# A change to a kernel

A Trainium2 kernel in raw Bass. Each change is traced through the code before it is run; then its result is given, and at the end why.

## The inputs

From the reference program:

~~~python
D_MODEL = 1024
BATCH = 1
SEQ = 512
DEPTH = 2
HEAD_DIM = 64
N_HEADS_A = 8
N_HEADS_B = 8
WIDTH_A = N_HEADS_A * HEAD_DIM
WIDTH_B = N_HEADS_B * HEAD_DIM
DILATED_CONFIGS = ((128, 1), (512, 4), (2048, 16))
SEG = 128
Q_BLOCK = 128
RET_HEADS = 4
RET_QK_DIM = D_MODEL // RET_HEADS
RET_V_DIM = 2 * D_MODEL // RET_HEADS
RET_CHUNK = 128
MLP_HIDDEN = 4 * D_MODEL
RMS_EPS = 1e-6
GN_EPS = 1e-6
EVEN_IN = 3 * WIDTH_A + 3 * WIDTH_B + N_HEADS_B
ODD_IN = 6 * D_MODEL
N_EVEN = (DEPTH + 1) // 2
N_ODD = DEPTH // 2
kernel_name = "hybrid_dilated_fox_retention_trunk"
_drawn_inputs = setup_inputs
def setup_inputs(seed: int = 0) -> dict:
    key = jax.random.key(seed)
    ks = jax.random.split(key, 12)
    f32 = jnp.float32
    out_scale = (2.0 * DEPTH) ** -0.5
    def dense(k, shape, fan_in, scale=1.0):
        return jax.random.normal(k, shape, f32) * (scale * fan_in ** -0.5)
    return {
        "x": jax.random.normal(ks[0], (BATCH, SEQ, D_MODEL), f32),
        "norm_mix_g": 1.0 + 0.02 * jax.random.normal(ks[1], (DEPTH, D_MODEL), f32),
        "norm_ffn_g": 1.0 + 0.02 * jax.random.normal(ks[2], (DEPTH, D_MODEL), f32),
        "even_w_in": dense(ks[3], (N_EVEN, D_MODEL, EVEN_IN), D_MODEL),
        "even_b_f": 2.0 + 0.5 * jax.random.normal(ks[4], (N_EVEN, N_HEADS_B), f32),
        "even_w_out": dense(ks[5], (N_EVEN, WIDTH_A + WIDTH_B, D_MODEL), WIDTH_A + WIDTH_B, out_scale),
        "odd_w_in": dense(ks[6], (N_ODD, D_MODEL, ODD_IN), D_MODEL),
        "odd_w_out": dense(ks[7], (N_ODD, 2 * D_MODEL, D_MODEL), 2 * D_MODEL, out_scale),
        "ffn_w_in": dense(ks[8], (DEPTH, D_MODEL, MLP_HIDDEN), D_MODEL),
        "ffn_w_out": dense(ks[9], (DEPTH, MLP_HIDDEN, D_MODEL), MLP_HIDDEN, out_scale),
        "final_g": 1.0 + 0.02 * jax.random.normal(ks[10], (D_MODEL,), f32),
    }
def setup_inputs(seed=0):
    import zlib
    import numpy as np
    out = dict(_drawn_inputs(seed))
    spreads = {}
    factors = {'norm_mix_g': 3.677, 'norm_ffn_g': 3.289, 'final_g': 2.927}
    for name, (base, spread) in spreads.items():
        noise = np.random.default_rng([zlib.crc32(name.encode()), seed]).standard_normal(out[name].shape)
        drawn = base * np.exp(spread * noise) if base else spread * noise
        out[name] = jnp.asarray(drawn.astype(out[name].dtype))
    for name, factor in factors.items():
        out[name] = (out[name] * factor).astype(out[name].dtype)
    return out
~~~

## The kernel

This version passes the check below. Parts that the changes do not touch are left out, as marked.

~~~python
from contextlib import ExitStack
import numpy as np
import concourse.bass as bass
from concourse import mybir
F32 = mybir.dt.float32
F32R = mybir.dt.float32r
BF16 = mybir.dt.bfloat16
F16 = mybir.dt.float16
ALU = mybir.AluOpType
ACT = mybir.ActivationFunctionType
P = 128
S = 512
# ... lines 13 to 77 left out
def load_tile(key):
    return TILES[key[:2]][loads_of(*key[:2]).index(key[2])]
# ... lines 80 to 109 left out
def use_done(use, t=1):
# ... lines 111 to 114 left out
def split_count(kind, n, part, half):
    if kind == "qk" and n:
        i = QK_VALUES.index(part)
# ... lines 118 to 130 left out
def out_added(p, i, t=1):
    return 14 * p + OUT_ADDS[p].index((i, t)) + 1
# ... lines 133 to 195 left out
def landed_count(h):
    return OWN.index(h) + 1 if h in OWN else h + 1 - sum(own < h for own in OWN)
# ... lines 198 to 203 left out
def trunk(nc, x_in, norm_mix_g, norm_ffn_g, even_w_in, even_b_f, even_w_out, odd_w_in, odd_w_out,
# ... lines 205 to 213 left out
    with ExitStack() as ctx:
# ... lines 215 to 310 left out
        def panel_part(s, a, k):
            return w_slots[PAIRS[s][k // 4]][:, a, k % 4, :]
        def panel_quarter(s, a, c):
            return w_slots[PAIRS[s][c // 2]][:, a, 2 * (c % 2):2 * (c % 2) + 2, :]
        def w_flat(slot, a, half):
            return w_slots[slot][:, a].rearrange("p k n -> p (k n)")[:, 1024 * half:1024 * half + 1024]
        def residual_part(i, t):
            rows, cols = PRODUCTS[i][4]
            return x[:, 2 * rows + t, 512 * cols:512 * cols + 512]
        def out_part_of(i, t):
            rows, cols = PRODUCTS[i][4]
            return x[:, 2 * (1 - rows) + t, 512 * cols:512 * cols + 512]
        def hidden_part(j, b, tokens):
            return hf[:, 4 * j + 2 * b:4 * j + 2 * b + 2, tokens]
        def used(use):
            kind, n, part = USES[use]
            if kind == "qk" and n == 0:
                return (qa_done, 1) if part == 0 else (qk_done, 4)
            return p_done, use_done(use)
        def f32_block(norm, i, b):
            tile = token_tile(norm, i)
            if norm in (2, 3):
                return a_blocks("odd")[f"{tile // 2 + 1}{b + 1}"][:, :, P * (tile % 2):P * (tile % 2) + P]
            return hf[:, 4 * b:4 * b + 4, P * tile:P * tile + P]
        def pair_of(first, b):
            return bank[first + b][:, :].rearrange("p (k n) -> p k n", k=2)
        rq_parts = arena_q[:, 4096:8192].rearrange("p (a w k n) -> p a w k n", a=2, w=2, k=2)
        qf = arena[:, 6144:8192].rearrange("p (w k n) -> p w k n", w=2, k=2)
        QK_SUMS = {h: {"X": (2, 3), "Y": 0, "Z": 1} if h == 2 else {"X": (0, 1), "Y": 2, "Z": 3} for h in range(1, RH)}
        att_parts = arena_q[:, 8192:10752].rearrange("p (a n) -> p a n", a=2)
        att_tmp = arena[:, 0:1024].rearrange("p (s n) -> p s n", s=2)
        y_sb = arena[:, 0:2048].rearrange("p (t n) -> p t n", t=TT)
        decay = (arena[:, 2048:2560], gain[:, 0:512])
        y_even = arena[:, 2048:4096].rearrange("p (k n) -> p k n", k=4)
        y_odd = arena[:, 8192:10240].rearrange("p (k n) -> p k n", k=4)
        third_tmp = arena[:, 0:1024].rearrange("p (k n) -> p k n", k=4)
        out_ring = [[arena_q[:, o:o + 1024].rearrange("p (k n) -> p k n", k=4) for o in parts]
                    for parts in ((5120, 7168), (4096, 6144), (0, 1024))]
# ... lines 349 to 354 stand in the diff
        high_banks = ctx.enter_context(nc.psum_tensor("banks4", [P, 2048], F32))
        bank = [low_banks[i // 2][:, 512 * (i % 2):512 * (i % 2) + 512] for i in range(4)]
        bank += [high_banks[:, 512 * i:512 * i + 512] for i in range(4)]
        pv = high_banks[:, 512:1536]
        def wide_part(i, b, cols):
# ... lines 360 to 365 stand in the diff
            return parts_f if h >= 8 and h % 2 == 0 else parts_r
        def turned_of(h):
            return turned_own[OWN.index(h)] if h in OWN else turned_main
        def landed(h, u):
            return (p_own if h in OWN else p_landed)[TURN_OF[u]], 16 * landed_count(h)
        def hi_of(h, u):
            return parts_of(h)[:, UNIT_AT[u]:UNIT_AT[u] + P * UNIT_BLOCKS[u]]
        def lo_of(h, u):
            o = UNIT_AT[u] + P * UNIT_BLOCKS[u]
            return parts_of(h)[:, o:o + P * UNIT_BLOCKS[u]]
        raw_landed = [sem(f"raw_landed{c}") for c in range(4)]
        hi_split = sem("hi_split")
        lo_split = sem("lo_split")
        job_done = sem("job_done")
        aev = sem("aev")
        lev = sem("lev")
        last_query = sem("last_query")
        dev = sem("dev")
        x_landed = [sem(f"x_landed{t}") for t in range(TT)]
        ident_landed = sem("ident_landed")
        const_landed = sem("const_landed")
        wf_landed = sem("wf_landed")
        gain_landed = sem("gain_landed")
        first_gain = sem("first_gain")
        decay_landed = [sem(f"decay_landed{n}") for n in range(2)]
        mask_made = sem("mask_made")
        half_made = sem("half_made")
        half_square = sem("half_square")
        last_part = sem("last_part")
        base_added = sem("base_added")
        last_added = sem("last_added")
        half_scaled = sem("half_scaled")
        first_done = sem("first_done")
        tile_scaled = sem("tile_scaled")
        last_half = sem("last_half")
        sum_joined = sem("sum_joined")
        zeros_made = sem("zeros_made")
        gain_turned = sem("gain_turned")
# ... lines 404 to 474 left out
        rs_done = sem("rs_done")
        att_prod = sem("att_prod")
# ... lines 477 to 635 left out
        def _(pe):
# ... lines 637 to 652 left out
            def first_stage(g, i):
# ... lines 654 to 657 left out
                if g % CHUNKS == 0:
                    if op in (S1, S4, S2, S3):
                        pe.wait_ge(hs_lo, 4 * (norm - 1) + (S1, S4, S2, S3).index(op) + 1)
                    else:
                        pe.wait_ge(hT_lo, ht_count(norm, *{A11: (1, 0), A12: (1, 1), A22: (3, 1)}[op]))
                for b in range(2):
# ... lines 664 to 691 left out
                    for m in range(2):
# ... lines 693 to 696 left out
                        for k in range(4):
# ... lines 698 to 701 left out
                            for n, (p, q) in enumerate(PASSES):
                                c = P * (2 * b + m)
                                mm = pe.matmul(bank[first + b][:, 256 * m:256 * m + 256],
                                               w_slots[use_slot(use)][:, p, k, c:c + P], h_ops[:, H_BLOCK[op], q, k, :],
                                               start=(i < 3 and m == 0 and k == 0 and n == 0),
                                               stop=(k == 3 and n == 2), skip_group_check=True)
                    mm.then_inc(p_done, 1)
            def wide_first_stage(g, i):
                use = first_use(g, i)
                op, value = FIRST[i]
                for b in range(2):
# ... lines 713 to 726 left out
                    for m in range(2):
                        dst = bank[wide_bank(i, b) + m]
                        c = P * (2 * b + m)
                        for k in range(4):
                            if b == 0 and m == 0 and k % 2 == 0:
                                pe.wait_ge(m_lo, 2 * use + k // 2 + 1)
                            if i in WIDE:
                                pe.matmul(dst.rearrange("p (q n) -> p q n", q=2), w_slots[use_slot(use)][:, 0, k, c:c + P],
                                          h_ops[:, H_BLOCK[op], :, k, :],
                                          start=(i < 3 and k == 0), stop=(k == 3), skip_group_check=True)
                                mm = pe.matmul(dst[:, 0:256], w_slots[use_slot(use)][:, 1, k, c:c + P],
                                               h_ops[:, H_BLOCK[op], 0, k, :],
                                               start=False, stop=(k == 3), skip_group_check=True)
                            else:
                                for n, (p, q) in enumerate(PASSES):
                                    mm = pe.matmul(dst[:, 0:256], w_slots[use_slot(use)][:, p, k, c:c + P],
                                                   h_ops[:, H_BLOCK[op], q, k, :],
                                                   start=(i == 0 and k == 0 and n == 0), stop=(k == 3 and n == 2),
                                                   skip_group_check=True)
                    mm.then_inc(p_done, 1)
            def second_stage(g, i, t, turned=None):
# ... lines 748 to 759 left out
                for k in range(4):
# ... lines 761 to 769 left out
                    for n, (a, b) in enumerate(PASSES):
                        mm = pe.matmul(bank[first + t][:, :], a_ring[a_slot(g, i)][:, a, k, P * t:P * t + P],
                                       w_slots[use_slot(use)][:, b, k, :],
                                       start=(starts and k == 0 and n == 0), stop=(k == 3 and n == 2), skip_group_check=True)
# ... lines 774 to 833 left out
            def gather_values(h):
# ... lines 835 to 837 left out
                for u in range(3):
                    pe.wait_ge(*landed(h, u))
                    block = UNIT_AT[u]
                    for tb in UNITS[u]:
                        for s in range(tb + 1):
# ... lines 843 to 845 left out
                            pe.matmul(pv[:, 256 * tb:256 * tb + 3 * HD], hi, v_parts[:, s, h % 8, :],
                                      start=(s == 0), stop=False, skip_group_check=True)
                            mm = pe.matmul(pv[:, 256 * tb + HD:256 * tb + 3 * HD], lo, v_parts[:, s, h % 8, HD:3 * HD],
                                           start=False, stop=(s == tb), skip_group_check=True)
# ... lines 850 to 948 left out
            def attention(h, g, v, pair, n):
# ... lines 950 to 952 left out
                if n in at and h is not None:
                    scores_unit(h, at.index(n))
# ... lines 955 to 984 left out
            def qk_part(h, q, part, tokens, waits):
                use = USE["qk", h, part]
                first = QK_BANK[q]
                for k in range(4):
                    if waits:
                        w_ready(use, k)
                    for i, (a, b) in enumerate(PASSES):
# ... lines 992 to 996 left out
                        mm = pe.matmul(dst, stat, mov, start=(part == 0 and k == 0 and i == 0 and tokens in (None, 1)),
                                       stop=(part == 1 and k == 3 and i == 2), skip_group_check=True)
# ... lines 999 to 1012 left out
                pe.wait_ge(hT_lo, HT_BASE[2] + 8)
                for q in range(4):
                    mm = qk_part(0, q, 0, 0, False)
                    if q == 3:
                        mm.then_inc(qa_done, 1)
                    mm = qk_part(0, q, 1, 0, False)
                    mm.then_inc(qk_done, 1)
            def r_qk(h):
                for i, (op, value, to) in enumerate(QK_ORDER):
                    use = USE["qk", h, i // 2]
                    for m in range(2):
                        if i == 0 and h == 2:
                            pe.wait_ge(o_added, out_added(0, 3, m))
                        elif i == 0:
                            pe.wait_ge(vg_copied[2], 2 * (h - 1) + m + 1)
                        elif i < 3 and h == 2:
                            pe.wait_ge(o_added, out_added(0, 6, 2 - i))
                        elif i < 3:
                            pe.wait_ge(v_lo, 4 * (h - 1) + (4 if i == 1 else 3))
                        elif i == 3:
                            pe.wait_ge(qk_copied[0], 2 * (h - 1) + m + 1)
                        elif i == 4:
                            pe.wait_ge(qk_copied[1], h)
                        elif i == 5:
                            pe.wait_ge(qk_copied[2], 2 * (h - 1) + m + 1)
                        else:
                            pe.wait_ge(qk_summed, 4 * (h - 1) + 3 + m)
                        if m == 0:
                            pe.wait_ge(m_lo, split_count("qk", h, value, 1))
                        if to == "X":
                            dst = bank[QK_SUMS[h]["X"][m]][:, 0:256]
                        else:
                            dst = bank[QK_SUMS[h][to]][:, 256 * m:256 * m + 256]
                        starts = i < 3 and (to == "X" or m == 0)
                        c = 256 * (i % 2) + P * m
                        for k in range(4):
                            for n, (p, q) in enumerate(PASSES):
                                mm = pe.matmul(dst, w_slots[use_slot(use)][:, p, k, c:c + P], h_ops[:, H_BLOCK[op], q, k, :],
                                               start=(starts and k == 0 and n == 0), stop=(k == 3 and n == 2),
# ... lines 1052 to 1068 stand in the diff
                use = USE["vg", h, value]
                first = (2, 4, 0, 0, 2, 2, 2)[i]
                if h == 0 and op in (S1, S4, S2, S3):
                    pe.wait_ge(hs_lo, 4 + (S1, S4, S2, S3).index(op) + 1)
                for b in tiles:
                    if i == 0 and h == 0:
                        pe.wait_ge(qk_lo, b + 1)
                    elif i == 0:
                        pe.wait_ge(qk_lo, QK_LO_BASE[h] + (4 + b if h == 2 else 2))
                    elif i == 1 and h == 0:
                        pe.wait_ge(h_copied, 16)
                    elif i == 1 and h == 2:
                        pe.wait_ge(o_added, out_added(0, 2, b))
                    elif i == 1:
                        pe.wait_ge(y_copied, 4 * (h - 1) + b + 1)
                    elif i == 2:
                        pe.wait_ge(att_prod, 4 * h + 4)
                    elif i == 3:
                        pe.wait_ge(vg_copied[1], 2 * h + b + 1)
                    elif i == 4:
                        pe.wait_ge(vg_copied[0], 2 * h + b + 1)
                    elif i > 4:
                        pe.wait_ge(vg_summed, 6 * h + 2 * (i - 4) + b + 1)
                    for k in range(4):
                        if b == 0:
                            w_ready(use, k)
                        for n, (p, q) in enumerate(PASSES):
                            mm = pe.matmul(bank[first + b][:, :], h_ops[:, H_BLOCK[op], p, k, P * b:P * b + P],
                                           w_slots[use_slot(use)][:, q, k, :],
                                           start=(i < 3 and k == 0 and n == 0), stop=(k == 3 and n == 2),
                                           skip_group_check=True)
                    mm.then_inc(p_done, 1)
            def r_values(h, t):
                pe.wait_ge(att_ready, 4 * h + t + 1)
                if h % 2 and t >= 2:
                    pe.wait_ge(y_copied, 4 * (h - 1) + t + 1)
                for s in range(t + 1):
                    pe.wait_ge(v_lo, 4 * h + s + 1)
                    o = ATT_OFF[s] + P * (t - s)
# ... lines 1108 to 1124 left out
            def out_product(p, i, t):
# ... lines 1126 to 1138 left out
                for m, (k, n) in enumerate(order):
# ... lines 1140 to 1155 left out
                    mm = pe.matmul(bank[first + t][:, :], operand[:, k, P * t:P * t + P],
                                   w_slots[use_slot(use)][:, b, k, :],
                                   start=(starts and m == 0), stop=(m == 11), skip_group_check=True)
# ... lines 1159 to 1185 left out
        def _(act):
            def split(n, c, slot, first_job=None):
                if first_job is not None:
                    act.wait_ge(job_done, first_job)
                act.wait_ge(raw_landed[c], 32 * n + 32)
                nc.scalar.activation(panel_quarter(slot, 0, c), raw[:, c], ACT.Copy).then_inc(hi_split, 1)
# ... lines 1192 to 1232 left out
            def scaled_half(t):
                act.wait_ge(half_scaled, t - 1)
                act.wait_ge(rstd_ready, 16 + t + 1)
                half = xn_last[:, t - 2, 512:D]
                nc.scalar.activation(half, half, ACT.Copy, scale=rstd[:, t:t + 1]).then_inc(tile_scaled if t == 2 else last_half, 1)
# ... lines 1238 to 1259 left out
            def h_sum_hi(norm, op):
                act.wait_ge(s_made, sums_of(norm) + (S1, S2, S4, S3).index(op) + 1)
# ... lines 1262 to 1278 left out
            def qk_value_hi(n, value):
                i = QK_VALUES.index(value)
# ... lines 1281 to 1329 left out
            def operand_hi(g, i):
# ... lines 1331 to 1337 left out
                else:
                    act.wait_ge(s_made, sums_of(2 * (g // CHUNKS) + 1) + 4 * (g % CHUNKS + 1) + (S1, S2, S4, S3).index(op) + 1)
                nc.scalar.activation(a_ring[a_slot(g, i)][:, 0], a_source(1, op), ACT.Copy).then_inc(a_hi, 1)
            def mlp(g):
# ... lines 1342 to 1372 left out
                    part_copy(g, 2, 1)
                    w_hi_both(stage, 6)
                w_hi_both(stage + 1, 0)
                relu(g, 1)
                square(g, 1)
                relu(g, 2)
                square(g, 2)
                operand_hi(g, 0)
                operand_hi(g, 1)
                w_hi(stage + 1, 1, 0)
                relu_last(g, 0)
                w_hi(stage + 1, 1, 1)
                relu_last(g, 1)
                square(g, 3)
                operand_hi(g, 2)
                w_hi_both(stage + 1, 2)
                for i in range(3, 7):
                    operand_hi(g, i)
                    w_hi_both(stage + 1, i)
                if not last:
                    w_hi_both(stage + 2, 0)
                    w_hi_both(stage + 2, 1)
                elif g < CHUNKS:
                    use_hi_both(("qk", 0, 0))
                    square_sum(2, 0)
                    square_sum(2, 1)
                    use_hi(("qk", 0, 1), 0)
                    h_parts(2, 0)
                    h_parts(2, 1)
                    use_hi(("qk", 0, 1), 1)
                    square_sum(2, 2)
                    square_sum(2, 3)
                    h_parts(2, 2)
                    h_parts(2, 3)
                else:
                    square_sum(4, 0)
                    square_sum(4, 1)
                    half_sum(2)
# ... lines 1411 to 1418 stand in the diff
            def norm_tiles(norm):
                stage = 2 * CHUNKS * (norm // 2)
                if norm == 1:
                    square_sum(norm, 0)
                    square_sum(norm, 1)
                h_parts(norm, 0)
                if norm == 1:
                    square_sum(norm, 2)
                    h_parts(norm, 1)
                    square_sum(norm, 3)
                    w_hi_both(stage, 1)
                    w_hi(stage, 2, 0)
                else:
                    h_parts(norm, 1)
                    square_sum(norm, 2)
                    w_hi_both(stage, 1)
                    square_sum(norm, 3)
                    w_hi(stage, 2, 0)
                h_parts(norm, 2)
                turned_hi(norm, 2, 1)
                if norm == 3:
                    w_hi(stage, 2, 1)
                h_parts(norm, 3)
                if norm == 1:
                    w_hi(stage, 2, 1)
                turned_hi(norm, 3, 1)
            act.dma_start(ident[:, :], c_ident).then_inc(ident_landed, 16)
# ... lines 1446 to 1453 stand in the diff
            split(0, 3, 1)
            hT_parts(0, 1)
            square_sum(0, 2)
            square_sum(0, 3)
            hT_parts(0, 2)
            hT_parts(0, 3)
            act.wait_ge(wf_landed, 16)
            nc.scalar.activation(wf_stack[:, :, 0:32].rearrange("p k (a n) -> p k a n", a=4),
                                 wf.rearrange("p k (a n) -> p k a n", a=1).to_broadcast([P, KT, 4, NFOX]),
                                 ACT.Copy).then_inc(wf_hi, 1)
            def exps(h, tbs):
                for tb in tbs:
                    c = ORDER.index(tb)
                    act.wait_ge(logit_ready, 4 * h + c + 1)
                    n = P * (tb + 1)
                    v = prob[:, h % 2, OFF[tb]:OFF[tb] + n]
                    pair, k = h // 2, 2 * tb + h % 2
                    nc.scalar.activation(v, v, ACT.Exp, bias=negmax[:, h % 2, c:c + 1], scale=-1.0,
                                         accum_out=den[:, pair % 2, k:k + 1]).then_inc(prob_ready, 1)
            def output_hi(pair):
                act.wait_ge(oT_done, pair + 1)
                nc.scalar.activation(oT[0][:, pair, :], bank[7][:, :], ACT.Copy, scale=P_SCALE ** -1).then_inc(oT_hi, 1)
            def parts_hi(g, u):
                act.wait_ge(prob_ready, 4 * g + (1, 2, 4)[u])
                if same_parts_before(g) is not None:
                    act.wait_ge(*landed(same_parts_before(g), u))
                o, n = OFF[UNITS[u][0]], P * UNIT_BLOCKS[u]
                nc.scalar.activation(hi_of(g, u), prob[:, g % 2, o:o + n], ACT.Copy, scale=P_SCALE).then_inc(p_hi, 1)
            def step(h, g, v, pair, next_split=None):
                for u in range(3):
                    if g is not None:
                        parts_hi(g, u)
                if h is not None:
                    exps(h, UNITS[0])
                if next_split is not None:
                    split_for(next_split)
                if h is not None:
                    exps(h, UNITS[1])
# ... lines 1492 to 1495 left out
            def split_for(j):
                n = (j - 1) // 4 if j > GATE_JOB else 0
                q = j - e_first_job(n)
                split(n + 1, q, n % 2, e_first_job(n) if q == 0 else None)
# ... lines 1500 to 1571 left out
            def qk_part_hi(h, part):
                act.wait_ge(qk_summed, 4 * (h - 1) + (1, 2, 4)[part])
                w, tokens = ((0, LOW), (1, LOW), (1, HIGH))[part]
                nc.scalar.activation(rq_parts[:, 0, w, :, tokens], qf[:, w, :, tokens], ACT.Copy).then_inc(qk_hi, 1)
            def qk_last_hi(h, m):
                act.wait_ge(p_done, product_done(("qk", h, T4), m))
                nc.scalar.activation(rq_parts[:, 0, 0, m, HIGH], bank[QK_SUMS[h]["X"][m]][:, 0:256], ACT.Copy).then_inc(qk_hi, 1)
# ... lines 1579 to 1583 left out
            def r_qk_hi(h, q):
                act.wait_ge(qk_done, 4 * h + q + 1)
                src = bank[QK_BANK[q]]
                nc.scalar.activation(rq_parts[:, 0, q // 2, q % 2, :], src[:, :], ACT.Copy).then_inc(qk_hi, 1)
            def r_att_hi(h, s):
                o, n = ATT_OFF[s], S - P * s
                act.wait_ge(att_prod, 4 * h + s + 1)
                nc.scalar.activation(att_parts[:, 0, o:o + n], att_tmp[:, s % 2, 0:n], ACT.Copy).then_inc(att_hi, 1)
            def r_scale(h, t):
                n = value_order(h).index(t)
# ... lines 1594 to 1605 left out
            def out_operand_hi(p, i):
# ... lines 1607 to 1617 left out
                else:
                    act.wait_ge(os_made, 4 * p + (S1, S2, S4, S3).index(op) + 1)
# ... lines 1620 to 1624 left out
            def vg_copy(h, n, b):
                act.wait_ge(p_done, use_done(USE["vg", h, FIRST[(0, 2, 3)[n]][1]], b))
                if n == 0:
                    act.wait_ge(rs_done, 4 * h + 4)
# ... lines 1629 to 1749 left out
        def _(dve):
            def split(n, c, slot):
                dve.wait_ge(hi_split, 4 * n + c + 1)
                nc.vector.tensor_tensor(panel_quarter(slot, 1, c), raw[:, c], panel_quarter(slot, 0, c).bitcast(F32),
                                        ALU.subtract).then_inc(lo_split, 1)
            def variance(norm, t):
                dve.wait_ge(ss_ready, 4 * norm + t + 1)
                nc.vector.tensor_scalar(var[:, t:t + 1], ssum[:, t:t + 1], 1.0 / D, EPS, ALU.mult,
                                        ALU.add).then_inc(var_ready, 1)
# ... lines 1759 to 1772 left out
            def first_half(t):
                dve.wait_ge(rstd_ready, 16 + t + 1)
                nc.vector.scalar_tensor_tensor(out=xn_last[:, t - 2, 0:512], in0=x[:, token_tile(4, t), 0:512],
                                               scalar=rstd[:, t:t + 1], in1=gain[:, 0:512], op0=ALU.mult,
                                               op1=ALU.mult).then_inc(first_done, 1)
# ... lines 1778 to 1826 left out
                    if norm == 2 or t < 2 or b == 1:
                        dve.wait_ge(h_copied, 8 * (norm - 1) + 2 * t + b + 1)
                        dve.wait_ge(hT_hi, ht_count(norm, t, b))
                        tile = token_tile(norm, t)
                        block, c = 2 * (tile // 2) + b, P * (tile % 2)
                        nc.vector.tensor_tensor(h_ops[:, block, 1, :, c:c + P], f32_block(norm, t, b),
                                                h_ops[:, block, 0, :, c:c + P].bitcast(F32),
                                                ALU.subtract).then_inc(hT_lo, 1)
            def residual(parity, f, t, jobs_done):
                dve.wait_ge(job_done, jobs_done)
                v = x[:, t, 512 * f:512 * f + 512]
                nc.vector.tensor_tensor(v, bank[parity][:, :], v, ALU.add).then_inc(dev, 1)
            def use_lo(key, half):
                use = USE[key]
                dve.wait_ge(m_hi, 2 * use + half + 1)
                nc.vector.tensor_tensor(w_flat(use_slot(use), 1, half),
                                        raws[use_tile(key)][:, 1024 * half:1024 * half + 1024],
                                        w_flat(use_slot(use), 0, half).bitcast(F32), ALU.subtract).then_inc(m_lo, 1)
            def use_lo_both(key):
                use_lo(key, 0)
                use_lo(key, 1)
            def w_lo(stage, i, half):
                use_lo(("mlp", stage, VALUES[stage % 2][i]), half)
            def first_normed(t, half):
                dve.wait_ge(gain_spread, half + 1)
                dve.wait_ge(rstd_ready, t + 1)
                if t >= 2:
                    dve.wait_ge(xnT_done, 2 * (t - 2) + 2)
                c = slice(512 * half, 512 * half + 512)
                done = xn_half if half == 0 else xn_ready
                nc.vector.scalar_tensor_tensor(out=xn[:, t % 2, c], in0=x[:, t, c], scalar=rstd[:, t:t + 1],
                                               in1=bank[2 + half][:, :], op0=ALU.mult, op1=ALU.mult).then_inc(done, 1)
            def norm_of(t):
                variance(0, t)
                first_normed(t, 0)
                first_normed(t, 1)
            dve.wait_ge(gain_turned, 1)
            nc.vector.tensor_copy(gain_cols, bank[0][:, 0:KT]).then_inc(gain_col, 1)
# ... lines 1865 to 1874 stand in the diff
            split(0, 2, 1)
            split(0, 3, 1)
            hT_parts(0, 1)
            norm_of(2)
            norm_of(3)
            hT_parts(0, 2)
            hT_parts(0, 3)
            dve.wait_ge(const_landed, 16 * 4)
            dve.wait_ge(wf_hi, 1)
            nc.vector.tensor_tensor(wf_stack[:, :, 32:GATE_COLS], wf, wf_stack[:, :, 0:NFOX].bitcast(F32),
                                    ALU.subtract).then_inc(wf_lo, 1)
            def logits(h, u):
                if h == 0 and u == 0:
                    dve.wait_ge(negc_ready, 1)
                if u == 0:
                    if h < 8:
                        dve.wait_ge(table_ready, h + 1)
                if h >= 2:
                    dve.wait_ge(p_lo, 3 * (h - 2) + u + 1)
                dve.wait_ge(score_done, 3 * h + u + 1)
                col = 0
                for tb in UNITS[u]:
                    n = P * (tb + 1)
                    c = ORDER.index(tb)
                    if h < 8:
                        tab = table[:, h % 2, S - n:S]
                    else:
                        tab = table[:, h % 2, 0:n] if tb else first_block[:, :]
                        dve.wait_ge(mask_made, 4 * (h - 8) + (4, 4, 3, 1)[tb])
                    nc.vector.tensor_tensor_reduce(
                        out=prob[:, h % 2, OFF[tb]:OFF[tb] + n], in0=bank[2 + (3 * h + u) % 2][:, col:col + n],
                        in1=tab, scale=-1.0, scalar=BIG, op0=ALU.add, op1=ALU.min,
                        accum_out=negmax[:, h % 2, c:c + 1]).then_inc(logit_ready, 1)
                    col += n
            def parts_lo(g, u):
                dve.wait_ge(p_hi, 3 * g + u + 1)
                o, n = OFF[UNITS[u][0]], P * UNIT_BLOCKS[u]
                nc.vector.scalar_tensor_tensor(out=lo_of(g, u), in0=prob[:, g % 2, o:o + n], scalar=P_SCALE, in1=hi_of(g, u),
# ... lines 1913 to 1979 left out
            for n, (kind, i) in enumerate(E_PANELS):
                for q in range(4):
# ... lines 1982 to 1990 left out
                    if kind != "out" and n + 1 not in POOL_PANELS:
                        split(n + 1, q, n % 2)
# ... lines 1993 to 2007 left out
                    if kind == "out":
# ... lines 2009 to 2011 left out
                        if n == 6:
                            if q == 0:
                                split(7, 3, 0)
                        elif q < 2:
                            w_lo(0, 0, q)
                    if kind == "out" and i == 1:
                        variance(1, q)
# ... lines 2019 to 2026 left out
                if n == 5:
                    for st in TAIL:
                        if st[1:3] == (None, 15):
                            dve.wait_ge(lo_split, 4 * 7)
                            split(7, 0, 0)
                        step(*st)
                        if st[1:3] == (None, 15):
                            split(7, 1, 0)
                            split(7, 2, 0)
# ... lines 2036 to 2068 left out
            def h_sum_lo(norm, op):
                dve.wait_ge(hs_hi, 4 * (norm - 1) + (S1, S4, S2, S3).index(op) + 1)
# ... lines 2071 to 2131 left out
            def mlp(g):
# ... lines 2133 to 2202 left out
                add_product(g, 1, 1)
                operand_lo(g, 4)
                w_lo_both(stage + 1, 4)
                add_product(g, 2, 0)
                add_product(g, 2, 1)
                operand_lo(g, 5)
                w_lo_both(stage + 1, 5)
                add_product(g, 3, 0)
                add_product(g, 3, 1)
                add_product(g, 4, 0)
                operand_lo(g, 6)
                add_product(g, 4, 1)
                w_lo_both(stage + 1, 6)
                if not last:
                    w_lo(stage + 2, 0, 0)
                    add_product(g, 5, 0)
                    w_lo(stage + 2, 0, 1)
                    add_product(g, 5, 1)
                    w_lo_both(stage + 2, 1)
                    return
                norm = 2 if g < CHUNKS else 4
                if norm == 2:
                    use_lo(("qk", 0, 0), 0)
                variance(norm, 0)
                if norm == 4:
                    variance(4, 1)
                    add_product(g, 5, 0)
                    scale_half(2)
                    normed(4, 0)
                    joined_variance(0)
                    add_product(g, 5, 1)
                    last_base()
                    last_variance(0)
                    scale_half(3)
                    normed(4, 1, 0)
                    add_product(g, 6, 0)
                    normed(4, 1, 1)
                    last_add(LOW)
# ... lines 2241 to 2248 stand in the diff
                normed(norm, 0)
                variance(norm, 1)
                add_product(g, 5, 1)
                normed(norm, 1)
                h_parts(2, 0)
                use_lo(("qk", 0, 0), 1)
                h_parts(2, 1)
                add_product(g, 6, 0)
                use_lo(("qk", 0, 1), 0)
                add_product(g, 6, 1)
                use_lo(("qk", 0, 1), 1)
                variance(norm, 2)
                normed(norm, 2)
                variance(norm, 3)
                normed(norm, 3)
                h_parts(2, 2)
                h_parts(2, 3)
            for g in range(CHUNKS):
                mlp(g)
            def qk_value_lo(n, value):
                i = QK_VALUES.index(value)
                use, (tile, cols) = USE["qk", n, i // 2], qk_source(n, value)
                src = raws[tile].rearrange("p (k n) -> p k n", k=4)[:, :, cols]
                hi, lo = (w_slots[use_slot(use)][:, a, :, 256 * (i % 2):256 * (i % 2) + 256] for a in range(2))
                for half in range(2):
                    k = slice(2 * half, 2 * half + 2) if value == T4 else slice(0, 4)
                    if half == 0 or value == T4:
                        dve.wait_ge(m_hi, 2 * use + i % 2 + half + 1)
                        nc.vector.tensor_tensor(lo[:, k], src[:, k], hi[:, k].bitcast(F32), ALU.subtract).then_inc(m_lo, 1)
            def qk_made_here(value):
                (to, to_cols), (of, of_cols) = qk_source(2, B11), qk_source(2, "B12" if value == T1 else B22)
                dve.wait_ge(m_lo, split_count("qk", 2, B11 if value == T1 else T1, 1))
                for half in range(2):
                    dve.wait_ge(m_landed[2 * of + half], LANDED["qk", 2, 0 if value == T1 else 1])
                    k = slice(2 * half, 2 * half + 2)
                    a, b = (raws[tile].rearrange("p (k n) -> p k n", k=4)[:, k, cols] for tile, cols in ((to, to_cols), (of, of_cols)))
                    nc.vector.tensor_tensor(a, a, b, ALU.add).then_inc(qk_made, 1)
            def qk_sum(h, part):
                dve.wait_ge(qk_copied[2 * part], 2 * h)
                dve.wait_ge(p_done, product_done(("qk", h, (B21, B22)[part])))
                v = qf[:, part, :, LOW]
                nc.vector.tensor_tensor(v, v, bank[QK_SUMS[h]["ZY"[part]]][:, :].rearrange("p (k n) -> p k n", k=2),
                                        ALU.add).then_inc(qk_summed, 1)
            def qk_difference(h, m):
                dve.wait_ge(qk_copied[1], h)
                dve.wait_ge(p_done, product_done(("qk", h, T3), m))
                v = qf[:, 1, m, HIGH]
                nc.vector.tensor_tensor(v, v, bank[QK_SUMS[h]["X"][m]][:, 0:256], ALU.subtract).then_inc(qk_summed, 1)
            def qk_part_lo(h, part):
                dve.wait_ge(qk_hi, QK_LO_BASE[h] + part + 1)
                w, tokens = ((0, LOW), (1, LOW), (1, HIGH))[part]
                nc.vector.tensor_tensor(rq_parts[:, 1, w, :, tokens], qf[:, w, :, tokens],
                                        rq_parts[:, 0, w, :, tokens].bitcast(F32), ALU.subtract).then_inc(qk_lo, 1)
            def qk_last_lo(h, m):
                dve.wait_ge(qk_hi, QK_LO_BASE[h] + 4 + m)
                nc.vector.tensor_tensor(rq_parts[:, 1, 0, m, HIGH], bank[QK_SUMS[h]["X"][m]][:, 0:256],
                                        rq_parts[:, 0, 0, m, HIGH].bitcast(F32), ALU.subtract).then_inc(qk_lo, 1)
            def r_qk_lo(h, q):
                dve.wait_ge(qk_hi, 4 * h + q + 1)
                src = bank[QK_BANK[q]]
                hi, lo = (rq_parts[:, a, q // 2, q % 2, :] for a in range(2))
                nc.vector.tensor_tensor(lo, src[:, :], hi.bitcast(F32), ALU.subtract).then_inc(qk_lo, 1)
            def att_product(h, s):
                n = S - P * s
                if s == 0:
                    dve.wait_ge(decay_landed[h % 2], 16 * (h // 2) + 16)
                if s == 0 and h == 0:
                    dve.wait_ge(hs_lo, 8)
                if s == 0 and h % 2:
                    dve.wait_ge(yT_done, 4 * (h - 1) + 4)
                if s >= 2:
# ... lines 2320 to 2327 stand in the diff
                dve.wait_ge(att_hi, 4 * h + s + 1)
                nc.vector.tensor_tensor(att_parts[:, 1, o:o + n], att_tmp[:, s % 2, 0:n],
                                        att_parts[:, 0, o:o + n].bitcast(F32), ALU.subtract).then_inc(att_ready, 1)
            def r_norm(h):
                def stats(t):
                    nc.vector.bn_stats(gn_stats[:, t, :], bank[4 + t][:, :]).then_inc(gn_st, 1)
                def aggregate(t):
                    nc.vector.bn_aggr(gn_mv[:, t, :], gn_stats[:, t, :]).then_inc(gn_ag, 1)
                dve.wait_ge(ro_done, 4 * h + 1)
                stats(0)
                dve.wait_ge(ro_done, 4 * h + 2)
                dve.wait_ge(gn_st, 4 * h + 1)
                stats(1)
                aggregate(0)
                for t in range(4):
                    dve.wait_ge(gn_ag, 4 * h + t + 1)
                    if t < 2:
                        dve.wait_ge(ro_done, 4 * h + t + 3)
                        dve.wait_ge(gn_st, 4 * h + t + 2)
                        stats(t + 2)
                    if t == 2:
                        dve.wait_ge(gn_st, 4 * h + 4)
                    nc.vector.tensor_scalar(gn_var[:, t:t + 1], gn_mv[:, t, 1:2], EPS, None, ALU.add).then_inc(gn_v, 1)
                    if t < 3:
                        aggregate(t + 1)
                    dve.wait_ge(g_ready, 4 * h + t + 1)
                    nc.vector.scalar_tensor_tensor(out=y_sb[:, t, :], in0=bank[4 + t][:, :], scalar=gn_mv[:, t, 0:1],
                                                   in1=y_sb[:, t, :], op0=ALU.subtract,
                                                   op1=ALU.mult).then_inc(y_part, 1)
            def out_stats(h, n):
                dve.wait_ge(ro_done, 4 * h + n + 1)
                t = value_order(h)[n]
                nc.vector.bn_stats(gn_stats[:, t, :], bank[4 + t][:, :]).then_inc(gn_st, 1)
            def out_spread(h, n):
                dve.wait_ge(gn_st, 4 * h + n + 1)
                t = value_order(h)[n]
                nc.vector.bn_aggr(gn_mv[:, t, :], gn_stats[:, t, :]).then_inc(gn_ag, 1)
                dve.wait_ge(gn_ag, 4 * h + n + 1)
                nc.vector.tensor_scalar(gn_var[:, t:t + 1], gn_mv[:, t, 1:2], EPS, None, ALU.add).then_inc(gn_v, 1)
# ... lines 2367 to 2499 left out
            def r_out(p):
# ... lines 2501 to 2560 left out
                variance(3, 0)
                use_lo(weights[6], 0)
                normed(3, 0)
                variance(3, 1)
# ... lines 2565 to 2573 left out
                variance(3, 2)
# ... lines 2575 to 2578 left out
                variance(3, 3)
# ... lines 2580 to 2590 left out
        def _(pool):
# ... lines 2592 to 2779 left out
            pool.dma_start(decay[0], c_decay[:, 0, :]).then_inc(decay_landed[0], 16)
# ... lines 2781 to 2785 left out
            for h in range(RH):
                weight_sum("vg", h, T1)
                if h == 0:
                    pool.wait_ge(hs_lo, 8)
                    pool.dma_start(decay[1], c_decay[:, 1, :]).then_inc(decay_landed[1], 16)
# ... lines 2791 to 2802 left out
                if h == 1:
                    pool.wait_ge(oa_lo, 6)
                    for n in range(2):
                        pool.dma_start(decay[n], c_decay[:, 2 + n, :]).then_inc(decay_landed[n], 16)
# ... lines 2807 to 2814 left out
def constants():
# ... lines 2816 to 2825 left out
    decay = np.where(rel[:, None, :] >= 0, np.exp(log_g[None, :, None] * np.maximum(rel, 0)[:, None, :]), 0.0) / 16.0
    return {"c_ident": eye, "c_causal": causal, "c_delta": np.maximum(dist, 0).astype(np.float32),
            "c_lncount": lncount, "c_decay": decay.astype(np.float32)}
# ... lines 2829 to 2842 left out
~~~

## The check

Each version is built for the chip and then run in the instruction-level simulator with its race detector on. The run must end, and the outputs must be finite and agree with the reference within bounds. A version can fail by a data race, a semaphore race, a deadlock, NaN or inf, wrong values, a read of memory that it has not written, or a refusal by the build. The simulator fills memory that was never written with NaN and refuses most reads of bytes that still belong to an earlier tile. The race detector takes semaphore waits and drains, with what follows from them, as order. Queue order serves between TensorE's matmuls and transposes, except in the row-tile case below; on another engine it does not order a compute instruction's write after an earlier compute instruction's read, whatever the distance. It also counts as data races, when nothing orders them, two engines on one PSUM bank and 32-partition quadrant, reads included; two matmuls from different row tiles of one tiling mode into one bank and quadrant; and two Pool instructions in which different Q7 cores both read or both write the same 16 partitions, the cores being counted from each operand's start partition. A wait on an engine's compute instruction covers its earlier compute instructions. Most reads of SBUF or PSUM bytes last written under another tensor's name are refused, padding included.

## Change 1, to the kernel above

~~~diff
--- before.py
+++ after.py
@@ -349,6 +349,7 @@
         rv_parts = [arena_q[:, o:o + 2048].rearrange("p (t n) -> p t n", t=TT) for o in (4096, 6144)]
         rv_f = arena[:, 6144:8192].rearrange("p (t n) -> p t n", t=TT)
         ATT_OFF = (0, 512, 896, 1152)
+        SCORE_ORDER = (0, 1, 3, 2)
         QK_BANK = (2, 3, 0, 1)
         oT = [arena_r[:, 0:8, :], arena_r[:, 8:16, :]]
         low_banks = [ctx.enter_context(nc.psum_tensor(f"banks{i}", [P, 1024], F32)) for i in (0, 2)]
@@ -360,6 +361,8 @@
             first = wide_bank(i, b)
             two = low_banks[first // 2][:, :] if first < 4 else high_banks[:, 512 * (first - 4):512 * (first - 4) + 1024]
             return two.rearrange("p (m n) -> p m n", m=2)[:, :, cols]
+        def score_part(s):
+            return (bank[0][:, 0:512], bank[1][:, 0:384], bank[0][:, 0:256], bank[1][:, 384:512])[s]
         def parts_of(h):
             if h in OWN:
                 return parts_own[OWN.index(h)]
@@ -1052,17 +1055,18 @@
                                                skip_group_check=True)
                         mm.then_inc(p_done, 1)
             def r_scores(h):
-                for s in range(4):
+                for s in SCORE_ORDER:
                     if s == 0:
                         pe.wait_ge(qk_lo, QK_LO_BASE[h + 1])
-                    if s >= 2:
-                        pe.wait_ge(att_prod, 4 * h + s - 1)
+                    if s == 2:
+                        pe.wait_ge(att_prod, 4 * h + 1)
                     n = S - P * s
                     for k in range(2):
                         for i, (a, b) in enumerate(PASSES):
-                            mm = pe.matmul(bank[s % 2][:, 0:n], rq_parts[:, a, 1, k, P * s:P * s + P],
+                            mm = pe.matmul(score_part(s), rq_parts[:, a, 1, k, P * s:P * s + P],
                                            rq_parts[:, b, 0, k, S - n:S],
-                                           start=(k == 0 and i == 0), stop=(k == 1 and i == 2))
+                                           start=(s != 3 and k == 0 and i == 0), stop=(k == 1 and i == 2),
+                                           skip_group_check=True)
                     mm.then_inc(rs_done, 1)
             def value_gate(h, i, tiles=range(2)):
                 op, value = FIRST[i]
@@ -1411,8 +1415,8 @@
                     half_sum(TT - 1)
                     second_half_sum()
                     last_square(LOW)
+                    scaled_half(2)
                     last_square(HIGH)
-                    scaled_half(2)
                     scaled_half(3)
                     act.wait_ge(last_half, 1)
                     act.dma_start(out_tiles[token_tile(4, TT - 1)][:, 512:D], xn_last[:, 1, 512:D]).then_inc(out_saved[1], 16)
@@ -1446,8 +1450,8 @@
             act.dma_start(gain_rows, gains[0].rearrange("a (k n) -> (a k) n", n=P)).then_inc(first_gain, 16)
             square_sum(0, 0)
             split(0, 0, 1)
+            split(0, 1, 1)
             hT_parts(0, 0, (0,))
-            split(0, 1, 1)
             square_sum(0, 1)
             split(0, 2, 1)
             hT_parts(0, 0, (1,))
@@ -1865,10 +1869,10 @@
             variance(0, 0)
             first_normed(0, 0)
             split(0, 0, 1)
+            first_normed(0, 1)
             hT_parts(0, 0, (0,))
-            first_normed(0, 1)
+            variance(0, 1)
             split(0, 1, 1)
-            variance(0, 1)
             hT_parts(0, 0, (1,))
             first_normed(1, 0)
             first_normed(1, 1)
@@ -2241,8 +2245,8 @@
                     joined_variance(1)
                     last_add(HIGH)
                     last_variance(1)
+                    first_half(2)
                     last_variance(2)
-                    first_half(2)
                     first_half(3)
                     return
                 add_product(g, 5, 0)
@@ -2320,8 +2324,8 @@
                     dve.wait_ge(att_ready, 4 * h + s - 1)
                 elif h:
                     dve.wait_ge(att_ready, 4 * h)
-                dve.wait_ge(rs_done, 4 * h + s + 1)
-                nc.vector.tensor_tensor(att_tmp[:, s % 2, 0:n], bank[s % 2][:, 0:n], decay[h % 2][:, 0:n],
+                dve.wait_ge(rs_done, 4 * h + SCORE_ORDER.index(s) + 1)
+                nc.vector.tensor_tensor(att_tmp[:, s % 2, 0:n], score_part(s), decay[h % 2][:, 0:n],
                                         ALU.mult).then_inc(att_prod, 1)
             def att_low(h, s):
                 o, n = ATT_OFF[s], S - P * s
~~~

### Trace

1. The hunks, in order.
- H1 adds `SCORE_ORDER = (0, 1, 3, 2)`.
- H2 adds `score_part(s)`: s=0 is bank[0][0:512], s=1 is bank[1][0:384], s=2 is bank[0][0:256], s=3 is bank[1][384:512].
- H3 changes PE `r_scores`. Blocks run in SCORE_ORDER. The `att_prod` wait remains for s=2 only, with value 4h+1. The destination is `score_part(s)`, there is no `start` for s=3, and `skip_group_check=True` is added.
- H4 puts ACT `scaled_half(2)` before `last_square(HIGH)`.
- H5 puts ACT `split(0, 1, 1)` before `hT_parts(0, 0, (0,))`.
- H6 changes the DVE order to `first_normed(0, 1)`, `hT_parts(0, 0, (0,))`, `variance(0, 1)`, `split(0, 1, 1)`.
- H7 puts DVE `first_half(2)` before `last_variance(2)`.
- H8 makes DVE `att_product` wait `rs_done >= 4h + SCORE_ORDER.index(s) + 1` and read `score_part(s)`.

2. Shapes. With n = 512 − 128s, the moving operand `rq_parts[:, b, 0, k, S - n:S]` has 512, 384, 256 and 128 columns for s = 0..3. The parts are 512, 384, 256 and 512 − 384 = 128 columns wide, so they match. Each part lies in one bank and holds fp32. The DVE product takes one PSUM input and one SBUF input, `decay[h % 2][:, 0:n]`. All operands are legal.

3. Written bits for s=3. Does a group without `start` add onto stale data?
- The Trainium skill, "PSUM — Partial Sum Buffer", states that a first matmul clears the bits of the whole 2 KiB bank on the quadrants it writes. A later matmul without the flag overwrites where the bit is clear.
- s=1 starts in bank[1] with a 128-column stationary operand, so all four quadrants are cleared. It then sets columns 0:384 only.
- s=3 follows on PE. Its first matmul finds 384:512 clear and overwrites, and the rest accumulate. No other start in bank[1] lies between them in `r_scores`.
- s=2 starts in bank[0], whose s=0 group is complete. The sums are right.

4. `rs_done` counts for h=0. PE increments once per block: s=0 gives 1, s=1 gives 2, s=3 gives 3 and s=2 gives 4. The DVE waits are 1 for s=0, 2 for s=1, index(2)+1 = 4 for s=2, and index(3)+1 = 3 for s=3. Each names its own producer. For h=1 the values are 5, 6, 8, 7, and for h=3 they are 13, 14, 16, 15. `vg_copy` waits `rs_done >= 4 * h + 4`, which is still the last matmul of the head. No cycle arises among these counts: PE s=2 needs `att_prod >= 4h+1`, and of the `rs_done` counts that product needs only `rs_done >= 4h+1`.

5. bank[0]. PE s=2 overwrites columns 0:256 after `pe.wait_ge(att_prod, 4 * h + 1)`, the increment of `att_product(h, 0)`, which reads bank[0]. The write therefore follows the read. `att_product(h, 2)` reads after `rs_done >= 4h+4`. The next printed writer, `value_gate` with i=2 into banks 0 and 1, waits `att_prod >= 4 * h + 4`, which covers all four products.

6. bank[1] and the removed wait. The old line `pe.wait_ge(att_prod, 4 * h + s - 1)` gave 4h+2 for s=3, so the second write into bank[1] followed the DVE read of s=1. Is that order still held?
- PE stream for h=0: s=0, s=1 (then `rs_done` = 2), and at once the six s=3 matmuls into bank[1][:, 384:512] (assuming three PASSES, as `i == 2` for `stop` implies). Neither `if s == 0` nor `if s == 2` applies to s=3, so it has no wait.
- DVE: `att_product(0, 1)` waits `rs_done >= 2` and reads bank[1][:, 0:384] on all 128 partitions.
- Read before write? The PE waits ahead of s=3 are `qk_lo >= QK_LO_BASE[h + 1]` and older ones. `att_product(0, 1)` needs `rs_done >= 2`, which comes after those waits, so none of them can cover it.
- Write before read? That needs `rs_done >= 3`, or a wait that implies it. The printed waits for s=1 are `rs_done >= 2` and, for h > 0, `att_ready >= 4h`, which belongs to the previous head. `att_product(0, 0)` waits for `rs_done >= 1`, `decay_landed` and `hs_lo`. `att_low(h, 0)` waits on `att_hi`, which comes from `r_att_hi` waiting `att_prod >= 4h+1`, which rests on `rs_done >= 4h+1`. None reaches 4h+3.
- The lines that call `att_product` and `r_att_hi` are left out, so instructions interleaved there are not seen.
- The columns are disjoint, but the check counts two engines on one bank and quadrant as a race. The same skill page warns that a different address in the same bank and quadrant still collides.
On the printed lines, the s=3 writes and the s=1 read share bank[1] with no order either way. The pattern repeats with `rs_done` 6 against 7 for h=1, and 14 against 15 for h=3.

7. H5 and H6, the start of the kernel. These run earlier than step 6.
- ACT `split(0, 1, 1)` waits `raw_landed[1] >= 32` and has no `first_job`. It writes `panel_quarter(1, 0, 1)` from `raw[:, 1]`. Its order among the ACT splits stays c = 0, 1, 2, 3, so `hi_split` = 2 still marks c=1.
- DVE `split(0, 1, 1)` waits `hi_split >= 2`, and the DVE splits keep their order too.
- `first_normed(0, 1)` waits `gain_spread >= 2` and `rstd_ready >= 1`. It now stands before `hT_parts(0, 0, (0,))`, so a cycle would need `gain_spread` = 2 to depend on that DVE call. The producer of `gain_spread` and the body of `hT_parts` for norm 0 are left out.
- `variance(0, 1)` waits `ss_ready >= 2` from ACT `square_sum(0, 1)`, which follows ACT `hT_parts(0, 0, (0,))`. It writes `var[:, 1:2]` and now follows `hT_parts(0, 0, (0,))`, which touches no printed `var` column. It lost the `hi_split >= 2` wait ahead of it, but keeps its own `ss_ready` wait on the `ssum` producer.
The printed waits form no cycle here.

8. H4 and H7, the end of the kernel, after step 6 in time.
- `first_half(2)` waits `rstd_ready >= 19`. `variance(4, 0)` and `variance(4, 1)` give `var_ready` its first two norm-4 counts. By position, `last_variance(1)` precedes the moved call, while `last_variance(2)` now follows it.
- If count 19 needed `last_variance(2)`, DVE would block itself. The body of `last_variance` and the producer of `rstd_ready` are left out, so this cannot be settled.
- ACT `scaled_half(2)` waits `half_scaled >= 1` (from `scale_half(2)`, early in the DVE tail) and `rstd_ready >= 19`, now ahead of `last_square(HIGH)`. It rests on the same unseen producer.
Any fault here would come later than the retention scores.

9. Weighing. Steps 2 to 5 close on printed lines. Step 7 shows no fault in what is printed, and step 8 is open but late. Step 6 leaves a PE write to bank[1][:, 384:512] and a DVE read of bank[1][:, 0:384] unordered. The order is missing on every schedule, and the first instance is head 0 of the retention layer. The run is expected to stop there with a PSUM bank conflict reported as a data race.

Verdict before the run: it fails with a data race (chance of passing: 12 in 100).

### Result

The version failed with a data race.

~~~text
PsumBankConflict: PSUM bank conflict (core 0): DVE READ(banks0) and the earlier PE WRITE(banks0) both use PSUM bank 1, partitions 0-31, and nothing orders them: the earlier instruction is PE instruction #3480 and engine DVE is only synchronized with PE instructions through #3474.
Prior Instruction I-4911 :  PE Matmult out=[dt.float32@banks0_set+896:[[1024, 128], [1, 128]]] in=[dt.float32r@arena_q_50_set+4992:[[10752, 128], [1, 128]], dt.float32r@arena_q_50_set+8064:[[10752, 128], [1, 128]]] start_tensor_calc=False stop_tensor_calc=True tile_size=(128, 128) tile_position=(0, 0)  update:S[rs_done]++1
Current Instruction I-13011 : DVE TensorTensor wait:S[rs_done]>=2 out=[dt.float32@arena_set+512:[[10752, 128], [1, 384]]] in=[dt.float32@banks0_set+512:[[1024, 128], [1, 384]], dt.float32@arena_set+2048:[[10752, 128], [1, 384]]] op=AluOpType.mult  update:S[att_prod]++1
~~~

## Trying a fix

Step 6 found it. PE #3480 is the sixth s=3 matmul, at 896 = 512 + 384; DVE's `rs_done>=2` covers only #3474. The s=1 product must wait for 4h+3. A PE wait would also serve, but would restore the hold that the change removed.

~~~diff
--- before.py
+++ after.py
@@ -2325,5 +2325,5 @@
                 elif h:
                     dve.wait_ge(att_ready, 4 * h)
-                dve.wait_ge(rs_done, 4 * h + SCORE_ORDER.index(s) + 1)
+                dve.wait_ge(rs_done, 4 * h + (1, 3, 4, 3)[s])
                 nc.vector.tensor_tensor(att_tmp[:, s % 2, 0:n], score_part(s), decay[h % 2][:, 0:n],
                                         ALU.mult).then_inc(att_prod, 1)
~~~

Count 4h+3 covers all s=3 matmuls, so both bank 1 reads follow the last write there. No cycle arises: s=3 has no wait of its own, and s=2 needs only product 0, which still waits for 4h+1. Banks 0 and 1 are next written after all four products. The remaining risk is the reordered tail, where the producer of `rstd_ready` 19 is left out and a deadlock or race could have been hidden. Chance of passing: 82 in 100.

The patched version passed the check.

The run confirms that waiting for 4h+3 orders the s=1 read behind the s=3 writes, and that the reordered start and tail pass in the simulator; the patched version was not run on a chip. The patch cures the fault. It gives up only the overlap of the s=1 product with the s=3 matmuls and keeps every hunk of the change except for the s=1 count in H8. A PE wait on `att_prod` 4h+2 before s=3 was the other place. No run tested a hunk alone.

## Why change 1 failed

The rule comes from the check and from the Trainium skill, "PSUM — Partial Sum Buffer": two engines may not use one bank and quadrant at once, even on disjoint columns. In the original kernel, `pe.wait_ge(att_prod, 4 * h + s - 1)` held s=3 behind the s=1 read.

By that page a run on the chip would go wrong when the two overlap, with a `PSUM_COLLISION` error and mostly wrong read data (not run).

The trace in hindsight. The forecast was right, and step 6 decided it. Step 6 rested partly on the left-out callers of `att_product`; the message shows they add no order. Its assumption of three PASSES fits the message's instruction numbers. Steps 7 and 8 rested on left-out producers of `gain_spread` and `rstd_ready`. The patched version differs from the failing one only in the `rs_done` wait, so it keeps those reorderings, and in the simulator they neither deadlock nor race. The trace named no second fault.

To carry over. When two matmul outputs are packed into disjoint columns of one PSUM bank and a PE wait is removed, check that each DVE or ACT access to that bank is ordered against every PE write to the same bank and quadrant, not only against its own producer.
